# A change to a kernel

A Trainium2 kernel in Tile for eight cores. Each change is traced through the code before it is run; then its result is given, and at the end why.

## The inputs

From the reference program:

~~~python
D_MODEL = 1024
BATCH = 1
SEQ = 512
DEPTH = 1
CHUNK = 64
D_MIX = D_MODEL
D_LRU = D_MIX // 2
D_SGU = D_MIX - D_LRU
LRU_HEADS = 8
LRU_HEAD_DIM = D_LRU // LRU_HEADS
CONV_WIDTH = 4
LRU_C = 8.0
SGU_HEADS = 8
SGU_HEAD_DIM = D_SGU // SGU_HEADS
SGU_BLOCK = 128
N_GROUPS = 4
EXPERTS_PER_GROUP = 8
N_EXPERTS = N_GROUPS * EXPERTS_PER_GROUP
TOP_K = 2
D_EXPERT = D_MODEL // 2
MOE_BLOCK = 512
EPS = 1e-6
kernel_name = "hybrid_rglru_gmlp_hmoe_block"
_drawn_inputs = setup_float32
def setup_float32(seed: int = 0) -> dict:
    key = jax.random.key(0)
    ks = jax.random.split(key, 32)
    f32 = jnp.float32
    L = DEPTH
    nrm = lambda k, shape, scale: jax.random.normal(k, shape, f32) * scale
    gain = lambda k, shape: 1.0 + 0.01 * jax.random.normal(k, shape, f32)
    base = jax.random.uniform(ks[10], (L, D_LRU), f32, 0.9, 0.999) ** (1.0 / LRU_C)
    lru_lambda = jnp.log(base) - jnp.log1p(-base)
    return {
        "x": nrm(ks[0], (BATCH, SEQ, D_MODEL), 1.0),
        "c": nrm(ks[1], (BATCH, D_MODEL), 1.0),
        "ada_w": nrm(ks[2], (L, D_MODEL, 6 * D_MODEL), D_MODEL ** -0.5),
        "ada_b": nrm(ks[3], (L, 6 * D_MODEL), 0.01),
        "norm1_g": gain(ks[4], (L, D_MODEL)),
        "w_in": nrm(ks[5], (L, D_MODEL, 2 * D_MIX), D_MODEL ** -0.5),
        "conv_w": nrm(ks[6], (L, CONV_WIDTH, D_LRU), CONV_WIDTH ** -0.5),
        "conv_b": nrm(ks[7], (L, D_LRU), 0.01),
        "gate_a_w": nrm(ks[8], (L, LRU_HEADS, LRU_HEAD_DIM, LRU_HEAD_DIM), LRU_HEAD_DIM ** -0.5),
        "gate_a_b": nrm(ks[9], (L, D_LRU), 0.01),
        "gate_i_w": nrm(ks[11], (L, LRU_HEADS, LRU_HEAD_DIM, LRU_HEAD_DIM), LRU_HEAD_DIM ** -0.5),
        "gate_i_b": nrm(ks[12], (L, D_LRU), 0.01),
        "lru_lambda": lru_lambda,
        "sgu_ln_g": gain(ks[13], (L, D_SGU)),
        "sgu_ln_b": nrm(ks[14], (L, D_SGU), 0.01),
        "sgu_w": nrm(ks[15], (L, SGU_HEADS, SGU_BLOCK, SGU_BLOCK), SGU_BLOCK ** -0.5),
        "sgu_b": gain(ks[16], (L, SGU_HEADS, SGU_BLOCK)),
        "w_out": nrm(ks[17], (L, D_MIX, D_MODEL), D_MIX ** -0.5),
        "norm2_g": gain(ks[18], (L, D_MODEL)),
        "router_group_w": nrm(ks[19], (L, D_MODEL, N_GROUPS), D_MODEL ** -0.5),
        "router_group_b": nrm(ks[20], (L, N_GROUPS), 0.01),
        "router_expert_w": nrm(ks[21], (L, D_MODEL, N_EXPERTS), D_MODEL ** -0.5),
        "router_expert_b": nrm(ks[22], (L, N_EXPERTS), 0.01),
        "expert_w1": nrm(ks[23], (L, N_EXPERTS, D_MODEL, D_EXPERT), D_MODEL ** -0.5),
        "expert_w3": nrm(ks[24], (L, N_EXPERTS, D_MODEL, D_EXPERT), D_MODEL ** -0.5),
        "expert_w2": nrm(ks[25], (L, N_EXPERTS, D_EXPERT, D_MODEL), D_EXPERT ** -0.5),
        "final_g": gain(ks[26], (D_MODEL,)),
    }
def setup_float32(seed=0):
    import zlib
    import numpy as np
    out = dict(_drawn_inputs(seed))
    spreads = {}
    factors = {'norm1_g': 12.86,
     'conv_b': 28.624,
     'gate_a_b': 64.0,
     'gate_i_b': 195.792,
     'sgu_ln_g': 200.0,
     'sgu_ln_b': 200.0,
     'sgu_b': 64.0,
     'norm2_g': 35.219,
     'router_group_b': 29.417,
     'router_expert_b': 118.173,
     'final_g': 164.374}
    for name, (base, spread) in spreads.items():
        noise = np.random.default_rng([zlib.crc32(name.encode()), seed]).standard_normal(out[name].shape)
        drawn = base * np.exp(spread * noise) if base else spread * noise
        out[name] = __import__('jax').numpy.asarray(drawn.astype(out[name].dtype))
    for name, factor in factors.items():
        out[name] = (out[name] * factor).astype(out[name].dtype)
    return out
def setup_inputs():
    return {k: jnp.asarray(v).astype(jnp.bfloat16) for k, v in setup_float32(0).items()}
~~~

## The kernel

This version passes the check below. Parts that the changes do not touch are left out, as marked.

~~~python
import math
import concourse.bass as bass
from concourse import mybir
BF = mybir.dt.bfloat16
F32 = mybir.dt.float32
ACT = mybir.ActivationFunctionType
OP = mybir.AluOpType
AX = mybir.AxisListType
ENG = mybir.EngineType
EPS = 1e-6
CAP = 72
OFF = 128 - CAP
OV = 2 * CAP - 128
def input_shard_spec():
    ax = ("core_a", "core_b", "hbm")
    return {
        "expert_w1": (None, ax, None, None),
        "expert_w3": (None, ax, None, None),
        "expert_w2": (None, ax, None, None),
        "ada_w": (None, ax, None),
        "c": (None, ax),
        "gate_a_w": (None, ax, None, None),
        "gate_i_w": (None, ax, None, None),
        "sgu_w": (None, ax, None, None),
        "sgu_b": (None, ax, None),
        "conv_w": (None, None, ax),
        "conv_b": (None, ax),
        "gate_a_b": (None, ax),
        "gate_i_b": (None, ax),
        "lru_lambda": (None, ax),
        "sgu_ln_g": (None, ax),
        "sgu_ln_b": (None, ax),
    }
def kernel(tc, ins, outs):
    nc = tc.nc
    ins = {k: v[tuple(slice(None) for _ in v.shape)] for k, v in ins.items()}
    V, S, G, T = nc.vector, nc.scalar, nc.gpsimd, nc.tensor
    with tc.sbuf_pool(name="sb", bufs=1) as pool, tc.psum_pool(name="ps", bufs=8) as pp:
        def sb(name, shape, dt=F32, tag=None):
            return pool.tile(shape, dt, name=name, tag=tag or name)
        def bank(name, dt=F32):
            return pp.tile([128, 512 if dt == F32 else 1024], dt, name=name, tag="bank")
        loads = []
        def after(i, j):
            tc.add_manual_dep(i.ins, j.ins.name, mybir.DependencyInfo(mybir.DependencyClass.Sync, mybir.DependencyReason.DATA))
        def ld(out, in_, depth=None, eng=None):
            i = (eng or nc.sync).dma_start(out=out, in_=in_)
            if depth:
                if len(loads) >= depth:
                    after(i, loads[-depth])
                loads.append(i)
            return i
# ... lines 53 to 55 left out
        Yall = sb("Yall", [128, 8, 128], BF)
        h2a = [sb("h2a%d" % h, [128, 4, 512], BF) for h in range(2)]
        Wd = sb("Wd", [128, 4, 4])
        Yr = [sb("Yr%d" % h, [128, 4, 512], BF) for h in range(2)]
        outA_ = sb("outA", [128, 8, 512], BF)
        outA = [outA_[0:64], outA_[64:128]]
        with tc.collective(replica_groups=[list(range(8))],
                           shared_outs=[modA[:], modB[:], statA[:], Yall[:], h2a[0][:], h2a[1][:], Wd[:],
                                        Yr[0][:], Yr[1][:], outA_[:]],
                           sems=12) as cc, \
                tc.manual_schedule(engines={ENG.SP, ENG.PE, ENG.Activation, ENG.DVE, ENG.Pool}):
            def send(i, dst, src, rep=None, rea=None, sizes=None):
                kw = dict(repeat=rep) if rep else dict(rearrange=rea)
                if sizes:
                    kw["sizes"] = sizes
                return cc.remote_dma_broadcast_einops(dst, src, remote_sem=cc.sems[i], **kw)
            def got(i, inc, dst):
                cc.wait_inc(cc.sems[i], inc, acquire=[dst])
            ccol = sb("ccol", [128, 1], BF)
            ld(ccol[:], ins["c"].rearrange("a p -> p a"))
            ada = sb("ada", [128, 6144], BF)
            ld(ada[:, 0:2048], ins["ada_w"][0][:, 0:2048])
            pidS = nc.sync.partition_id()
            xt = sb("xt", [128, 4, 1024], BF)
            xv = ins["x"][0].rearrange("(n p) d -> p n d", p=128)
            ld(xt[:, 0:2], xv[:, 0:2])
            vecs = sb("vecs", [65, 128], BF)
            chv = sb("chv", [8, 64], BF)
# ... lines 84 to 88 left out
            def small():
                def l(out, in_):
                    ld(out, in_, eng=nc.scalar)
                l(vecs[0:48], ins["ada_b"][0].rearrange("(m p) -> m p", p=128))
                l(vecs[48:56], ins["norm1_g"][0].rearrange("(m p) -> m p", p=128))
                l(vecs[56:64], ins["norm2_g"][0].rearrange("(m p) -> m p", p=128))
                l(vecs[64:65], ins["sgu_b"][0])
            def small2():
                def l(out, in_):
                    ld(out, in_, eng=nc.gpsimd)
                l(chv[0:4], ins["conv_w"][0])
                for i, n in enumerate(("conv_b", "gate_a_b", "gate_i_b", "lru_lambda")):
                    l(chv[4 + i:5 + i], ins[n])
                l(gw[:, 0], ins["gate_a_w"][0, 0])
                l(gw[:, 1], ins["gate_i_w"][0, 0])
                l(sguw[:], ins["sgu_w"][0, 0])
                l(lngb[:, 0], ins["sgu_ln_g"].broadcast_to([128, 64]))
                l(lngb[:, 1], ins["sgu_ln_b"].broadcast_to([128, 64]))
                l(wr[:, :, 0:4], ins["router_group_w"][0].rearrange("(k p) g -> p k g", p=128))
                l(wr[:, :, 4:36], ins["router_expert_w"][0].rearrange("(k p) g -> p k g", p=128))
                l(rb[:, 0:4], ins["router_group_b"].broadcast_to([64, 4]))
                l(rb[:, 4:36], ins["router_expert_b"].broadcast_to([64, 32]))
            win = sb("win", [128, 8, 4, 64], BF)
            wv = ins["w_in"][0].rearrange("(k p) (q c) -> p k q c", p=128, q=4)
            lw = [ld(win[:, k], wv[:, k, :, bass.ds(pidS * 64, 64)]) for k in range(8)]
            ld(xt[:, 2:4], xv[:, 2:4])
            D = 4
            for i in range(4):
                ld(ada[:, 2048 + 1024 * i:3072 + 1024 * i], ins["ada_w"][0][:, 2048 + 1024 * i:3072 + 1024 * i], D)
            wout = sb("wout", [128, 8, 1024], BF)
            for rr in range(4):
                for h in range(2):
                    wo = ins["w_out"][0, 512 * h:512 * h + 512].rearrange("(r c) d -> c r d", c=64)
                    ld(wout[64 * h:64 * h + 64, 2 * rr:2 * rr + 2], wo[:, 2 * rr:2 * rr + 2], D)
            w1, w3, w2 = {}, {}, {}
            def loadw(e, tag1, tag3, gate=None):
                for dst, name, tag in ((w1, "w1", tag1), (w3, "w3", tag3)):
                    t = sb("%s_%d" % (name, e), [128, 8, 512], BF, tag=tag)
                    src = ins["expert_" + name][0, e].rearrange("(k p) f -> p k f", p=128)
                    for i in range(4):
                        ld(t[:, 2 * i:2 * i + 2], src[:, 2 * i:2 * i + 2], D)
                    dst[e] = t
            for e in range(3):
                loadw(e, "w1_%d" % e, "w3_%d" % e)
            wz = sb("wz", [128, 512], BF)
            V.memset(wz[:], 0.0)
            pw = bank("warm")
            def warm(n):
                for i in range(n):
                    T.matmul(pw[:], wz[:, 0:128], wz[:], start=True, stop=True)
            warm(8)
            S.preload_act_table_set("natural_log_exp_and_others")
            th = sb("th", [128, 1])
            S.activation(th[:], ccol[:], ACT.Exp, scale=-1.0)
            small()
            idf = sb("idf", [128, 128])
            G.memset(idf[:], 0.0)
            G.affine_select(out=idf[:], in_=idf[:], compare_op=OP.not_equal, fill=1.0, base=0,
                            pattern=[[-1, 128]], channel_multiplier=1)
            mh = sb("mh", [128, 4])
            V.memset(mh[:], -0.5)
            cst = sb("cst", [128, 2])
            V.memset(cst[:, 0:1], EPS)
            V.memset(cst[:, 1:2], 0.25)
            onesb = sb("onesb", [128, 128], BF)
            V.memset(onesb[:], 1.0)
            selw = sb("selw", [128, 112], BF)
            V.memset(selw[:], 0.0)
            psuv = bank("psuv")
            V.memset(psuv[:], 0.0)
            trib = sb("trib", [128, 128], BF)
            G.affine_select(out=trib[:], in_=onesb[:], compare_op=OP.is_gt, fill=0.0, base=0,
                            pattern=[[1, 128]], channel_multiplier=-1)
            iof = sb("iof", [128, 4, CAP], tag="P")
            iot = sb("iot", [128, 4, CAP], BF)
            iov = sb("iov", [128, 4, OV])
            for e in range(2):
                G.iota(iof[:, e::2], pattern=[[0, 2], [1 - 2 * e, CAP]], base=-256 + e * (CAP - 1), channel_multiplier=0, allow_small_or_imprecise_dtypes=True)
                G.iota(iov[:, e::2], pattern=[[0, 2], [1 - 2 * e, OV]], base=CAP - 1 if e else OFF, channel_multiplier=0, allow_small_or_imprecise_dtypes=True)
            G.tensor_copy(iot[:], iof[:])
            idb = sb("idb", [128, 128], BF)
            V.tensor_copy(idb[:], idf[:])
            sel16 = sb("sel16", [128, 16])
            V.tensor_reduce(out=sel16[:], in_=idf[:].rearrange("p (a b) -> p b a", b=16), axis=AX.X, op=OP.add)
            V.tensor_copy(selw[:, 48:64], sel16[:])
            V.tensor_scalar(th[:], th[:], 1.0, None, OP.add)
            V.reciprocal(th[:], th[:])
            cond2 = sb("cond2", [128, 2], BF)
            V.tensor_mul(cond2[:, 0:1], th[:], ccol[:])
            V.scalar_tensor_tensor(cond2[:, 1:2], th[:], ccol[:], cond2[:, 0:1], OP.mult, OP.subtract)
            psmA = bank("psmA")
            for m in range(16):
                im = T.matmul(psmA[:, 2 * m:2 * m + 2], ada[:, 128 * m:128 * m + 128], cond2[:], start=True, stop=True)
                if m == 0:
                    after(lw[2], im)
            partA = sb("partA", [128, 16])
            V.tensor_reduce(out=partA[:], in_=psmA[:, 0:32].rearrange("p (m t) -> p m t", t=2), axis=AX.X, op=OP.add)
            incA = send(0, modA[:], partA[:], rep="R p f -> S p R f")
            small2()
            warm(3)
            xT = sb("xT", [128, 8, 512], BF)
            ssq = sb("ssq", [128, 4])
            rstd = sb("rstd", [128, 4])
            junk = sb("junk", [128, 1024], BF)
            wp2 = sb("wp2", [128, 1024], BF, tag="hs")
            def turnx(nn, k, eng):
                pst = bank("pst", BF)
                for kk in range(2):
                    for n in range(2):
                        T.transpose(pst[:, 256 * kk + 128 * n:256 * kk + 128 * n + 128],
                                    xt[:, 2 * nn + n, 128 * (k + kk):128 * (k + kk) + 128], idb[:])
                eng(xT[:, k:k + 2, 256 * nn:256 * nn + 256], pst[:, 0:512].rearrange("p (a b) -> p a b", a=2))
            def ssqx(nn, n, eng):
                a = ssq[:, 2 * nn + n:2 * nn + n + 1]
                if eng is V:
                    V.scalar_tensor_tensor(wp2[:], xt[:, 2 * nn + n], 1.0, xt[:, 2 * nn + n], OP.mult, OP.mult, accum_out=a)
                else:
                    S.activation(junk[:], xt[:, 2 * nn + n], ACT.Square, accum_out=a)
            def rstdx(nn):
                r = rstd[:, 2 * nn:2 * nn + 2]
                S.activation(r, ssq[:, 2 * nn:2 * nn + 2], ACT.Ln, scale=1.0 / 1024, bias=cst[:, 0:1])
                S.activation(r, r, ACT.Exp, scale=-0.5)
            for k in range(0, 8, 2):
                turnx(0, k, V.tensor_copy if k != 2 else S.copy)
            ssqx(0, 0, S)
            ssqx(0, 1, S)
            psv = bank("psv", BF)
            T.transpose(psv[:, 0:65], vecs[:], idb[0:65, 0:65])
            cv = sb("cv", [128, 65])
            V.tensor_copy(cv[:], psv[:, 0:65])
            warm(4)
            psv2 = bank("psv2", BF)
            ch = sb("ch", [64, 8])
            winf = win[:].rearrange("p k q c -> p k (q c)")
# ... lines 223 to 226 left out
            got(0, incA, modA[:])
            V.tensor_reduce(out=mA[:], in_=modA[:].rearrange("p r f -> p f r"), axis=AX.X, op=OP.add)
            V.tensor_add(mA[:], mA[:], cv[:, 0:16])
            V.scalar_tensor_tensor(sg1[:], mA[:, 8:16], 1.0, cv[:, 48:56], OP.add, OP.mult)
            def hi(k):
                if k < 3:
                    V.tensor_scalar(wp[:, 0, k], winf[:, k], sg1[:, k:k + 1], None, OP.mult)
                else:
                    S.activation(wp[:, 0, k], winf[:, k], ACT.Copy, scale=sg1[:, k:k + 1])
            def lo(k):
                V.scalar_tensor_tensor(wp[:, 1, k], winf[:, k], sg1[:, k:k + 1], wp[:, 0, k], OP.mult, OP.subtract)
            def uvmm(k, ns):
                for n in ns:
                    for hl in range(2):
                        T.matmul(psuv[:, 128 * n:128 * n + 128], xT[:, k, 128 * n:128 * n + 128], wp[:, hl, k, 128:256],
                                 start=False, stop=(k == 7 and hl == 1), skip_group_check=True)
            psz = [bank("psz%d" % hf) for hf in range(2)]
            def zmm(k, hf):
                for hl in range(2):
                    T.matmul(psz[hf][:, 0:256], wp[:, hl, k, 0:128], xT[:, k, 256 * hf:256 * hf + 256],
                             start=(k == 0 and hl == 0), stop=(k == 7 and hl == 1))
            psR = bank("psR")
            Rb = sb("Rb", [128, 512])
            def rmm(hf):
                for n in (2 * hf, 2 * hf + 1):
                    T.matmul(psR[:, 128 * n:128 * n + 128], rstd[:, n:n + 1].broadcast_to([128, 128]), idf[:], start=True, stop=True)
            hi(0)
            hi(1)
# ... lines 255 to 261 left out
            for k in range(8):
# ... lines 263 to 269 left out
                if k == 5:
                    T.transpose(psv2[0:64, 0:8], chv[:], idb[0:8, 0:8])
            S.copy(Rb[:, 0:256], psR[:, 0:256])
            V.tensor_copy(ch[:], psv2[0:64, 0:8])
            nsp = sb("nsp", [64, 1])
# ... lines 275 to 279 left out
            ssqx(1, 1, V)
            psb2 = bank("psb2")
            for o in (0, 2):
                for k in range(8):
                    T.matmul(psb2[:, 128 + o:130 + o], winf[:, k, 64 * o:64 * o + 128], sh1[:, k], start=(k == 0), stop=(k == 7))
            rstdx(1)
            bch = sb("bch", [128, 4])
            V.tensor_reduce(out=bch[:, 0:2], in_=psb2[:, 128:132].rearrange("p (a b) -> p a b", a=2), axis=AX.X, op=OP.add)
            swk = sb("swk", [64, 1])
            V.tensor_reduce(out=swk[:], in_=ch[:, 0:4], axis=AX.X, op=OP.add)
            V.tensor_scalar(bch[:, 2:3], bch[:, 0:1], -1.0, None, OP.mult)
            cbias = sb("cbias", [64, 1])
# ... lines 292 to 301 left out
            xc = sb("xc", [64, 512])
# ... lines 303 to 308 left out
            Y = sb("Y", [128, 8, 128], BF)
            Yv = Y[:].rearrange("p s (h t) -> p s h t", h=2)
            H = [slice(0, 256), slice(256, 512)]
            def conv(hf):
                c, o = H[hf], 256 * hf
                V.tensor_mul(q[:, 3 + o:259 + o], psz[hf][:, 0:256], Rb[:, c])
                if hf == 0:
                    turnx(1, 0, S.copy)
                    turnx(1, 2, S.copy)
                S.activation(xc[:, c], q[0:64, 3 + o:259 + o], ACT.Identity, scale=ch[:, 3:4], bias=cbias[:])
                for k in range(3):
                    V.scalar_tensor_tensor(xc[:, c], q[0:64, o + k:o + k + 256], ch[:, k:k + 1], xc[:, c], OP.mult, OP.add)
            def geluz(hf):
                c, o = H[hf], 256 * hf
                S.activation(gg[:, c], q[64:128, 3 + o:259 + o], ACT.Gelu_apprx_tanh, bias=bch[64:128, 0:1])
            psgt = [None, None]
            def gatemm(hf):
                c = H[hf]
                psgt[hf] = bank("psgate")
                T.matmul(psgt[hf][0:64, 0:256], gw[:, 0], xcb[:, c], start=True, stop=True)
                T.matmul(psgt[hf][0:64, 256:512], gw[:, 1], xcb[:, c], start=True, stop=True)
            def gatetanh(hf):
                c = H[hf]
                S.activation(tr[:, c], psgt[hf][0:64, 0:256], ACT.Tanh, scale=0.5, bias=hb[:, 0:1])
                S.activation(ti[:, c], psgt[hf][0:64, 256:512], ACT.Tanh, scale=0.5, bias=hb[:, 1:2])
# ... lines 334 to 354 left out
            U, W = slice(0, 64), slice(64, 128)
# ... lines 356 to 453 left out
            mB = sb("mB", [128, 32])
# ... lines 455 to 463 left out
            for k in range(8):
                for hl in range(2):
                    T.matmul(psrb[0:64, 0:36], mBh[:, 8 + k, hl:hl + 1].broadcast_to([128, 64]), wr[:, k],
                             start=(k == 0 and hl == 0), stop=(k == 7 and hl == 1))
            rbias = sb("rbias", [64, 36])
            V.tensor_add(rbias[:], psrb[0:64, 0:36], rb[:])
# ... lines 470 to 475 left out
            h2 = [sb("h2_%d" % h, [64, 512], BF) for h in range(2)]
            psx = [bank("psx%d" % pc) for pc in range(4)]
            pslg = bank("pslg")
            psh = bank("psh", BF)
            for pc in range(4):
                for m in (2 * pc, 2 * pc + 1):
                    for r in range(8):
                        for hl in range(2):
                            T.matmul(psx[pc][:, 64 * (m % 2):64 * (m % 2) + 64], wout[:, r, 128 * m:128 * m + 128],
                                     Yall[:, r, 64 * hl:64 * hl + 64], start=(r == 0 and hl == 0), stop=(r == 7 and hl == 1))
            for pc in range(5):
                ms = slice(2 * pc, 2 * pc + 2)
                if pc < 4:
                    for m in (2 * pc, 2 * pc + 1):
                        V.scalar_tensor_tensor(x2T[:, m], psx[pc][:, 64 * (m % 2):64 * (m % 2) + 64], mB[:, m:m + 1], xTo[:, m], OP.mult, OP.add)
                    for m in (2 * pc, 2 * pc + 1):
                        S.activation(tb[:, 0, m], x2T[:, m], ACT.Copy, scale=sg2[:, m:m + 1])
                    S.activation(sq[:, ms], x2T[:, ms], ACT.Square)
                if pc:
                    for m in (2 * pc - 2, 2 * pc - 1):
                        V.scalar_tensor_tensor(tb[:, 1, m], x2T[:, m], sg2[:, m:m + 1], tb[:, 0, m], OP.mult, OP.subtract)
                if pc < 4:
                    G.tensor_copy(x2b[:, 0, ms], x2T[:, ms])
                    G.tensor_sub(x2b[:, 1, ms], x2T[:, ms], x2b[:, 0, ms])
            for pc in range(4):
                for m in range(2 * pc, 2 * pc + 2):
                    T.matmul(pslg[0:64, 64:65], sq[:, m], onesb[:, 0:1], start=(m == 0), stop=(m == 7), skip_group_check=True)
                for m in range(2 * pc, 2 * pc + 2):
                    T.transpose(psh[0:64, 128 * m:128 * m + 128], tb[:, 0, m], idb[:])
                for k in range(2 * pc, 2 * pc + 2):
                    for hl in range(2):
                        T.matmul(pslg[0:64, 0:36], tb[:, hl, k], wr[:, k], start=False, stop=(k == 7 and hl == 1), skip_group_check=True)
            rs2 = sb("rs2", [64, 1])
            S.activation(rs2[:], pslg[0:64, 64:65], ACT.Ln, scale=1.0 / 1024, bias=cst[0:64, 0:1])
            S.activation(rs2[:], rs2[:], ACT.Exp, scale=-0.5)
            lg = sb("lg", [64, 36])
            V.scalar_tensor_tensor(lg[:], pslg[0:64, 0:36], rs2[:], rbias[:], OP.mult, OP.add)
            iH = S.activation(h2[0][:], psh[0:64, 0:512], ACT.Copy, scale=rs2[:])
            incH = [None, None]
            incH[0] = send(4, h2a[0][:], h2[0][:], rep="R (j p) f -> S (R p) j f", sizes=dict(p=16))
            loadw(3, "xT", "xt")
            w2[2] = sb("w2_2", [128, 4, 1024], BF)
            w2[3] = sb("w2_3", [128, 4, 1024], BF)
            w2[0] = sb("w2_0", [128, 4, 1024], BF, tag="ada")
            w2[1] = sb("w2_1", [128, 4, 1024], BF, tag="wout")
            fg = sb("fg", [64, 1024], BF)
            ld(fg[:], ins["final_g"].unsqueeze(0).broadcast_to([64, 1024]))
            for h in range(2):
                for e in (2, 3, 0, 1):
                    src = ins["expert_w2"][0, e].rearrange("(k p) f -> p k f", p=128)
                    for i in range(2):
                        ld(w2[e][:, 2 * i:2 * i + 2, 512 * h:512 * h + 512], src[:, 2 * i:2 * i + 2, 512 * h:512 * h + 512], D)
            psf = [bank("psf%d" % h) for h in range(3)]
            gm = sb("gm", [64, 1])
            V.tensor_reduce(out=gm[:], in_=lg[:, 0:4], axis=AX.X, op=OP.max)
            gsel = sb("gsel", [64, 4])
            V.tensor_scalar(gsel[:], lg[:, 0:4], gm[:], 1.0, OP.is_ge, OP.subtract)
            ml = sb("ml", [64, 4, 8])
            V.scalar_tensor_tensor(ml[:], gsel[:].unsqueeze(2).broadcast_to([64, 4, 8]), 1e30,
                                   lg[:, 4:36].rearrange("p (g e) -> p g e", g=4), OP.mult, OP.add)
            mlf = ml[:].rearrange("p g e -> p (g e)")
            ngm = sb("ngm", [64, 1])
            V.tensor_scalar(ngm[:], gm[:], -1.0, None, OP.mult)
            t8 = sb("t8", [64, 8])
            V.max(t8[:], mlf)
            eg = sb("eg", [64, 4])
            den = sb("den", [64, 1])
            S.activation(eg[:], lg[:, 0:4], ACT.Exp, bias=ngm[:], accum_out=den[:])
            nt1 = sb("nt1", [64, 1])
            V.tensor_scalar(nt1[:], t8[:, 0:1], -1.0, None, OP.mult)
            ex = sb("ex", [64, 32])
            S.activation(ex[:], mlf, ACT.Exp, bias=nt1[:])
            e2 = sb("e2", [64, 1])
            V.scalar_tensor_tensor(ex[:], mlf, t8[:, 1:2], ex[:], OP.is_ge, OP.mult, accum_out=e2[:])
            V.tensor_mul(den[:], e2[:], den[:])
            V.reciprocal(den[:], den[:])
            Ws = sb("Ws", [64, 8, 4])
            iW = V.tensor_scalar(Ws[:], ex[:].rearrange("p (s e) -> p s e", s=8), den[:], None, OP.mult)
            incW = send(6, Wd[:], Ws[:], rea="R (j p) S f -> S (R p) j f", sizes=dict(p=16))
            S.activation(h2[1][:], psh[0:64, 512:1024], ACT.Copy, scale=rs2[:])
            incH[1] = send(5, h2a[1][:], h2[1][:], rep="R (j p) f -> S (R p) j f", sizes=dict(p=16))
            S.preload_act_table_set("silu_and_others")
            after(loads[41], iH)
            after(loads[42], iW)
            for m in range(8):
                for hl in range(2):
                    for rows, p in ((slice(0, 64), 0),) if m < 4 else ((slice(0, 32), 1), (slice(32, 64), 2)):
                        T.matmul(psf[p][rows, 128 * (m % 4):128 * (m % 4) + 128], x2b[:, hl, m, rows], idb[:], start=(m % 4 == 0 and hl == 0), stop=False, skip_group_check=True)
            warm(14)
            got(6, incW, Wd[:])
            Mb = sb("Mb", [128, 4, 4], BF)
            V.tensor_scalar(Mb[:], Wd[:], 0.0, None, OP.is_gt)
            psp = bank("psp")
            Mf = Mb[:].rearrange("p j e -> p (j e)")
            T.matmul(psp[:, 0:16], trib[:], Mf, start=True, stop=False, skip_group_check=True)
            for j in range(3):
                T.matmul(psp[:, 4 * j + 4:16].rearrange("p (a b) -> p a b", b=4), onesb[:],
                         Mb[:, j:j + 1].broadcast_to([128, 3 - j, 4]), start=False, stop=(j == 2), skip_group_check=True)
            for j in range(4):
                T.matmul(psp[:, 16:20], onesb[:], Mb[:, j], start=False, stop=(j == 3), skip_group_check=True)
            pos = sb("pos", [128, 4, 4], BF)
            posf = pos[:].rearrange("p j e -> p (j e)")
            V.scalar_tensor_tensor(posf, Mf, -256.0, psp[:, 0:16], OP.mult, OP.add)
            P = sb("P", [128, 4, 4, CAP], BF)
            for j in range(4):
                V.tensor_tensor(P[:, j], iot[:], pos[:, j].unsqueeze(2).broadcast_to([128, 4, CAP]), OP.is_equal)
            msk = sb("msk", [128, 4, OV], BF)
            V.tensor_tensor(msk[:], iov[:], psp[:, 16:20].unsqueeze(2).broadcast_to([128, 4, OV]), OP.is_lt)
            Pw = sb("Pw", [128, 4, 2, 128], BF, tag="win")
            Po = sb("Po", [128, 4, 2, OV], BF)
            for j in range(4):
                Pv = P[:, j].rearrange("p (a b) c -> p a b c", b=2)
                Wv = Wd[:, j].rearrange("p (a b) -> p a b", b=2)
                G.tensor_mul(Pw[:, j, :, 0:CAP], Pv[:, :, 0], Wv[:, :, 0:1].broadcast_to([128, 2, CAP]))
                G.tensor_mul(Pw[:, j, :, CAP:128], Pv[:, :, 1, OV:CAP], Wv[:, :, 1:2].broadcast_to([128, 2, CAP - OV]))
                G.tensor_mul(Po[:, j], Pv[:, :, 1, 0:OV], Wv[:, :, 1:2].broadcast_to([128, 2, OV]))
                G.tensor_add(Pw[:, j, :, OFF:CAP], Pw[:, j, :, OFF:CAP], Po[:, j])
            def win_(e):
                o = 128 * (e // 2) + OFF * (e % 2)
                return slice(o, o + CAP)
            XT = sb("XT", [128, 8, 256], BF, tag="wp")
            def gath(k, j, psg):
                for e in range(4):
                    T.matmul(psg[:, win_(e)], h2a[k // 4][:, j, 128 * (k % 4):128 * (k % 4) + 128], P[:, j, e],
                             start=(j == 0 and e == 0), stop=(j == 3), skip_group_check=True)
            def gout(k, psg):
                if k % 2:
                    V.tensor_scalar(XT[:, k], psg[:, 0:256], mB[:, 8 + k:9 + k], None, OP.add)
                else:
                    S.activation(XT[:, k], psg[:, 0:256], ACT.Identity, bias=mB[:, 8 + k:9 + k])
            got(4, incH[0], h2a[0][:])
            pg = [bank("psg") for k in range(4)]
            for j in range(4):
                for k in range(4):
                    gath(k, j, pg[k])
            for k in range(4):
                gout(k, pg[k])
            got(5, incH[1], h2a[1][:])
            for k in range(4, 8):
                psg = bank("psg")
                for j in range(4):
                    gath(k, j, psg)
                gout(k, psg)
            at = [sb("at%d" % e, [128, 4, CAP], BF) for e in range(4)]
            for e in range(4):
                ps1 = bank("ps1")
                ps3 = bank("ps3")
                for w, ps in ((w1, ps1), (w3, ps3)):
                    for fc in range(4):
                        for k in range(8):
                            T.matmul(ps[:, CAP * fc:CAP * fc + CAP], w[e][:, k, 128 * fc:128 * fc + 128], XT[:, k, win_(e)],
                                     start=(k == 0), stop=(k == 7))
                if e == 0:
                    PT = sb("PT", [128, 2, 512], BF, tag="gg")
                    for s in range(2):
                        psT = bank("psT", BF)
                        for j in range(4):
                            T.transpose(psT[:, 128 * j:128 * j + 128], Pw[:, j, s], idb[:])
                        S.copy(PT[:, s], psT[:, 0:512])
                sl = sb("sl%d" % (e % 2), [128, 4, CAP], tag="xc" if e % 2 else "q")
                S.activation(sl[:].rearrange("p a b -> p (a b)"), ps1[:, 0:4 * CAP], ACT.Silu)
                ov = slice(OFF, CAP) if e % 2 == 0 else slice(0, OV)
                V.tensor_mul(sl[:, :, ov], sl[:, :, ov], msk[:, e].unsqueeze(1).broadcast_to([128, 4, OV]))
                V.tensor_mul(at[e][:].rearrange("p a b -> p (a b)"), sl[:].rearrange("p a b -> p (a b)"), ps3[:, 0:4 * CAP])
            S.preload_act_table_set("natural_log_exp_and_others")
            yT = sb("yT", [128, 8, 256], BF, tag="w1_0")
            ye = sb("ye", [128, 2, 1024], BF, tag="w3_0")
            Yp = [sb("Yp%d" % h, [128, 4, 512], BF, tag="w%d_1" % (1 + 2 * h)) for h in range(2)]
            def down(ms):
                for m in ms:
                    ps2 = bank("ps2")
                    for e in range(4):
                        for fc in range(4):
                            T.matmul(ps2[:, win_(e)], w2[e][:, fc, 128 * m:128 * m + 128], at[e][:, fc],
                                     start=(e == 0 and fc == 0), stop=(fc == 3), skip_group_check=True)
                    if m % 2:
                        V.tensor_scalar(yT[:, m], ps2[:, 0:256], mB[:, 24 + m:25 + m], None, OP.mult)
                    else:
                        S.activation(yT[:, m], ps2[:, 0:256], ACT.Copy, scale=mB[:, 24 + m:25 + m])
            def turn(h):
                for s in range(2):
                    pst2 = bank("pst2", BF)
                    for m in range(4):
                        T.transpose(pst2[:, 128 * m:128 * m + 128], yT[:, 4 * h + m, 128 * s:128 * s + 128], idb[:])
                    (V.tensor_copy if s % 2 else S.copy)(ye[:, s, 512 * h:512 * h + 512], pst2[:, 0:512])
            incR = [None, None, None]
            def comb(h, js):
                for j in js:
                    psc = bank("psc")
                    for s in range(2):
                        T.matmul(psc[:], PT[:, s, 128 * j:128 * j + 128], ye[:, s, 512 * h:512 * h + 512], start=(s == 0), stop=(s == 1))
                    if j == 3 and h == 1:
                        V.tensor_copy(Yp[h][:, j, 0:256], psc[:, 0:256])
                        S.copy(Yp[h][:, j, 256:512], psc[:, 256:512])
                    else:
                        (V.tensor_copy if j % 2 else S.copy)(Yp[h][:, j], psc[:])
                    if h == 1 and j % 2:
                        i = j // 2
                        incR[1 + i] = send(8 + 3 * i, Yr[1][:, 2 * i:2 * i + 2], Yp[1][:, 2 * i:2 * i + 2], rea="R (S p) j f -> S (R p) j f", sizes=dict(p=16))
                if h == 0 and j == 3:
                    incR[0] = send(7, Yr[0][:], Yp[0][:], rea="R (S p) j f -> S (R p) j f", sizes=dict(p=16))
            down(range(6))
            turn(0)
            down(range(6, 8))
            comb(0, (0, 1))
            turn(1)
            comb(0, (2, 3))
            comb(1, range(4))
            fs = sb("fs", [64, 4])
            xo = sb("xo", [64, 512], tag="mul")
            ob = sb("ob", [128, 512], BF)
            got(7, incR[0], Yr[0][:])
            for j in range(4):
                T.matmul(psf[0][0:64], selw[:, 48 - 16 * j:112 - 16 * j], Yr[0][:, j], start=False, stop=(j == 3), skip_group_check=True)
            S.activation(junk[0:64, 0:512], psf[0][0:64], ACT.Square, accum_out=fs[:, 0:1])
            V.tensor_mul(xo[:], psf[0][0:64], fg[:, 0:512])
            V.tensor_scalar(fs[:, 1:2], fs[:, 0:1], 1.0 / 1024, EPS, OP.mult, OP.add)
            incO = []
            R2 = [slice(0, 32), slice(32, 64)]
            for i in range(2):
                got(8 + 3 * i, incR[1 + i], Yr[1][:, 2 * i:2 * i + 2])
                for j in range(2):
                    T.matmul(psf[1 + i][R2[i]], selw[:, 48 - 16 * j:80 - 16 * j], Yr[1][:, 2 * i + j], start=False, stop=(j == 1), skip_group_check=True)
            for i in range(2):
                rows = R2[i]
                S.activation(junk[rows, 0:512], psf[1 + i][rows], ACT.Square, accum_out=fs[rows, 2:3])
                S.activation(fs[rows, 2:3], fs[rows, 2:3], ACT.Ln, scale=1.0 / 1024, bias=fs[rows, 1:2])
                S.activation(fs[rows, 2:3], fs[rows, 2:3], ACT.Exp, scale=-0.5)
                if i:
                    S.activation(ob[64:96], xo[rows], ACT.Copy, scale=fs[rows, 2:3])
                V.scalar_tensor_tensor(ob[64 * i + 32:64 * i + 64], psf[1 + i][rows], fs[rows, 2:3], fg[rows, 512:1024], OP.mult, OP.mult)
                if not i:
# ... lines 708 to 710 left out
            for i in range(2):
                got(9 + i, incO[i], outA[i])
                for h in range(2):
                    nc.sync.dma_start(out=ov[i, h], in_=outA_[64 * i + 32 * h:64 * i + 32 * h + 32])
~~~

## The check

Each version is built for the chip and then run in the instruction-level simulator with its race detector on. The run must end, and the outputs must be finite and agree with the reference within bounds. A version can fail by a data race, a semaphore race, a deadlock, NaN or inf, wrong values, a read of memory that it has not written, or a refusal by the build. The simulator fills memory that was never written with NaN and refuses most reads of bytes that still belong to an earlier tile. Tile gives a tile its slot at its first write; tiles of one tag take their slots in the order in which the code first writes them, while other ready work may be reordered; a deadlock over slots is found when the kernel is built. The race detector takes semaphore waits and drains, with what follows from them, as order. Queue order serves between TensorE's matmuls and transposes, except in the row-tile case below; on another engine it does not order a compute instruction's write after an earlier compute instruction's read, whatever the distance. It also counts as data races, when nothing orders them, two engines on one PSUM bank and 32-partition quadrant, reads included; two matmuls from different row tiles of one tiling mode into one bank and quadrant; and two Pool instructions in which different Q7 cores both read or both write the same 16 partitions, the cores being counted from each operand's start partition. A wait on an engine's compute instruction covers its earlier compute instructions. Most reads of SBUF or PSUM bytes last written under another tensor's name are refused, padding included.

## Change 1, to the kernel above

~~~diff
--- before.py
+++ after.py
@@ -11,6 +11,7 @@
 CAP = 72
 OFF = 128 - CAP
 OV = 2 * CAP - 128
+LIM = 40
 def input_shard_spec():
     ax = ("core_a", "core_b", "hbm")
     return {
@@ -166,6 +167,10 @@
                 G.iota(iof[:, e::2], pattern=[[0, 2], [1 - 2 * e, CAP]], base=-256 + e * (CAP - 1), channel_multiplier=0, allow_small_or_imprecise_dtypes=True)
                 G.iota(iov[:, e::2], pattern=[[0, 2], [1 - 2 * e, OV]], base=CAP - 1 if e else OFF, channel_multiplier=0, allow_small_or_imprecise_dtypes=True)
             G.tensor_copy(iot[:], iof[:])
+            io8 = sb("io8", [1, 8])
+            G.iota(io8[:], pattern=[[64, 8]], base=0, channel_multiplier=0, allow_small_or_imprecise_dtypes=True)
+            one8 = sb("one8", [1, 8])
+            V.memset(one8[:], 1.0)
             idb = sb("idb", [128, 128], BF)
             V.tensor_copy(idb[:], idf[:])
             sel16 = sb("sel16", [128, 16])
@@ -581,11 +586,28 @@
                 V.tensor_tensor(P[:, j], iot[:], pos[:, j].unsqueeze(2).broadcast_to([128, 4, CAP]), OP.is_equal)
             msk = sb("msk", [128, 4, OV], BF)
             V.tensor_tensor(msk[:], iov[:], psp[:, 16:20].unsqueeze(2).broadcast_to([128, 4, OV]), OP.is_lt)
+            cnt = sb("cnt", [128, 20])
+            V.tensor_copy(cnt[:], psp[:, 0:20])
+            lim = sb("lim", [128, 4])
+            for e in range(2):
+                V.tensor_scalar(lim[:, e::2], cnt[:, 17 - e:20:2], float(CAP), -1.0, OP.min, OP.mult)
+            V.tensor_scalar(lim[:], lim[:], 128.0, float(LIM), OP.add, OP.min)
+            kept = sb("kept", [128, 4, 4])
+            V.tensor_tensor(kept[:], cnt[:, 0:16].rearrange("p (j e) -> p j e", j=4), lim[:].unsqueeze(1).broadcast_to([128, 4, 4]), OP.is_lt)
+            Wm = sb("Wm", [128, 4, 4])
+            V.tensor_mul(Wm[:], Wd[:], kept[:])
+            over = sb("over", [128, 4])
+            V.tensor_sub(over[:], cnt[:, 16:20], lim[:])
+            nrf = sb("nrf", [1, 2])
+            V.tensor_reduce(out=nrf[:, 0:1], in_=over[0:1], axis=AX.X, op=OP.max)
+            V.scalar_tensor_tensor(io8[:], io8[:], nrf[:, 0:1], one8[:], OP.is_lt, OP.mult, accum_out=nrf[:, 1:2])
+            nri = sb("nri", [1, 1], mybir.dt.int32)
+            V.tensor_copy(nri[:], nrf[:, 1:2])
             Pw = sb("Pw", [128, 4, 2, 128], BF, tag="win")
             Po = sb("Po", [128, 4, 2, OV], BF)
             for j in range(4):
                 Pv = P[:, j].rearrange("p (a b) c -> p a b c", b=2)
-                Wv = Wd[:, j].rearrange("p (a b) -> p a b", b=2)
+                Wv = Wm[:, j].rearrange("p (a b) -> p a b", b=2)
                 G.tensor_mul(Pw[:, j, :, 0:CAP], Pv[:, :, 0], Wv[:, :, 0:1].broadcast_to([128, 2, CAP]))
                 G.tensor_mul(Pw[:, j, :, CAP:128], Pv[:, :, 1, OV:CAP], Wv[:, :, 1:2].broadcast_to([128, 2, CAP - OV]))
                 G.tensor_mul(Po[:, j], Pv[:, :, 1, 0:OV], Wv[:, :, 1:2].broadcast_to([128, 2, OV]))
@@ -637,9 +659,79 @@
                 ov = slice(OFF, CAP) if e % 2 == 0 else slice(0, OV)
                 V.tensor_mul(sl[:, :, ov], sl[:, :, ov], msk[:, e].unsqueeze(1).broadcast_to([128, 4, OV]))
                 V.tensor_mul(at[e][:].rearrange("p a b -> p (a b)"), sl[:].rearrange("p a b -> p (a b)"), ps3[:, 0:4 * CAP])
+            Yov = sb("Yov", [128, 4, 1024], BF, tag="w3_0")
+            for j in range(4):
+                G.memset(Yov[:, j], 0.0)
+            nr = nc.values_load(nri[0:1, 0:1], engines=(ENG.DVE, ENG.PE, ENG.Activation, ENG.Pool, ENG.SP), min_val=0, max_val=8)
+            with tc.If(nr > 0):
+                posx = sb("posx", [128, 4, 4])
+                io64 = sb("io64", [128, 64], tag="iov")
+                G.iota(io64[:], pattern=[[1, 64]], base=0, channel_multiplier=0, allow_small_or_imprecise_dtypes=True)
+                V.tensor_scalar(posx[:], Wd[:], 0.0, 1e6, OP.is_gt, OP.mult)
+                V.tensor_add(posx[:], posx[:], cnt[:, 0:16].rearrange("p (j e) -> p j e", j=4))
+                V.tensor_sub(posx[:], posx[:], lim[:].unsqueeze(1).broadcast_to([128, 4, 4]))
+                V.tensor_scalar(posx[:], posx[:], 1e6, None, OP.subtract)
+                fA = sb("fA", [128, 4096], BF, tag="xt")
+                fB = sb("fB", [128, 4096], BF, tag="w1_0")
+                PTf = sb("PTf", [128, 2, 512], BF, tag="w1_1")
+                wf = [sb("wf%d" % i, [128, 4096], BF, tag=t) for i, t in enumerate(("w1_2", "w3_2", "xT"))]
+                XTf = fA[:, 0:2048].rearrange("p (k c) -> p k c", k=8)
+                yTf = fA[:, 2048:4096].rearrange("p (k c) -> p k c", k=8)
+                yef = fB[:, 0:2048].rearrange("p (s d) -> p s d", s=2)
+                Pf = fB[:, 2048:3072].rearrange("p (j c) -> p j c", j=4)
+                Pwf = fB[:, 3072:4096].rearrange("p (j c) -> p j c", j=4)
+                slf = sb("slf", [128, 256], tag="q")
+                atf = sb("atf", [128, 256], BF, tag="xc")
+                with tc.For_i(0, nr, 1):
+                    for j in range(4):
+                        V.tensor_tensor(Pf[:, j].rearrange("p (e c) -> p e c", e=4), io64[:].unsqueeze(1).broadcast_to([128, 4, 64]),
+                                        posx[:, j].unsqueeze(2).broadcast_to([128, 4, 64]), OP.is_equal)
+                        V.tensor_tensor(Pwf[:, j].rearrange("p (e c) -> p e c", e=4), Pf[:, j].rearrange("p (e c) -> p e c", e=4),
+                                        Wd[:, j].unsqueeze(2).broadcast_to([128, 4, 64]), OP.mult)
+                    V.tensor_scalar(posx[:], posx[:], 64.0, None, OP.subtract)
+                    for k in range(8):
+                        pf = bank("pf")
+                        for j in range(4):
+                            T.matmul(pf[:, 0:256], h2a[k // 4][:, j, 128 * (k % 4):128 * (k % 4) + 128], Pf[:, j], start=(j == 0), stop=(j == 3))
+                        V.tensor_scalar(XTf[:, k], pf[:, 0:256], mB[:, 8 + k:9 + k], None, OP.add)
+                    for e in range(4):
+                        nc.sync.dma_start(out=wf[0][:].rearrange("p (k f) -> p k f", k=8), in_=ins["expert_w1"][0, e].rearrange("(k p) f -> p k f", p=128))
+                        nc.sync.dma_start(out=wf[1][:].rearrange("p (k f) -> p k f", k=8), in_=ins["expert_w3"][0, e].rearrange("(k p) f -> p k f", p=128))
+                        nc.sync.dma_start(out=wf[2][:].rearrange("p (k f) -> p k f", k=4), in_=ins["expert_w2"][0, e].rearrange("(k p) f -> p k f", p=128))
+                        pf1, pf3 = bank("pf1"), bank("pf3")
+                        for w, ps in ((wf[0], pf1), (wf[1], pf3)):
+                            for fc in range(4):
+                                for k in range(8):
+                                    T.matmul(ps[:, 64 * fc:64 * fc + 64], w[:, 512 * k + 128 * fc:512 * k + 128 * fc + 128], XTf[:, k, 64 * e:64 * e + 64],
+                                             start=(k == 0), stop=(k == 7))
+                        S.activation(slf[:], pf1[:, 0:256], ACT.Silu)
+                        V.tensor_mul(atf[:], slf[:], pf3[:, 0:256])
+                        for m in range(8):
+                            pf2 = bank("pf2")
+                            for fc in range(4):
+                                T.matmul(pf2[:, 0:64], wf[2][:, 1024 * fc + 128 * m:1024 * fc + 128 * m + 128], atf[:, 64 * fc:64 * fc + 64],
+                                         start=(fc == 0), stop=(fc == 3))
+                            V.tensor_scalar(yTf[:, m, 64 * e:64 * e + 64], pf2[:, 0:64], mB[:, 24 + m:25 + m], None, OP.mult)
+                    for s in range(2):
+                        for h in range(2):
+                            pt = bank("ptf", BF)
+                            for m in range(4):
+                                T.transpose(pt[:, 128 * m:128 * m + 128], yTf[:, 4 * h + m, 128 * s:128 * s + 128], idb[:])
+                            V.tensor_copy(yef[:, s, 512 * h:512 * h + 512], pt[:, 0:512])
+                        pt = bank("ptf", BF)
+                        for j in range(4):
+                            T.transpose(pt[:, 128 * j:128 * j + 128], Pwf[:, j, 128 * s:128 * s + 128], idb[:])
+                        V.tensor_copy(PTf[:, s], pt[:, 0:512])
+                    for j in range(4):
+                        for h in range(2):
+                            pc = bank("pcf")
+                            for s in range(2):
+                                T.matmul(pc[:], PTf[:, s, 128 * j:128 * j + 128], yef[:, s, 512 * h:512 * h + 512], start=(s == 0), stop=(s == 1))
+                            V.tensor_add(Yov[:, j, 512 * h:512 * h + 512], Yov[:, j, 512 * h:512 * h + 512], pc[:])
             S.preload_act_table_set("natural_log_exp_and_others")
-            yT = sb("yT", [128, 8, 256], BF, tag="w1_0")
-            ye = sb("ye", [128, 2, 1024], BF, tag="w3_0")
+            yy = sb("yy", [128, 4096], BF, tag="w1_0")
+            yT = yy[:, 0:2048].rearrange("p (k c) -> p k c", k=8)
+            ye = yy[:, 2048:4096].rearrange("p (s d) -> p s d", s=2)
             Yp = [sb("Yp%d" % h, [128, 4, 512], BF, tag="w%d_1" % (1 + 2 * h)) for h in range(2)]
             def down(ms):
                 for m in ms:
@@ -657,18 +749,14 @@
                     pst2 = bank("pst2", BF)
                     for m in range(4):
                         T.transpose(pst2[:, 128 * m:128 * m + 128], yT[:, 4 * h + m, 128 * s:128 * s + 128], idb[:])
-                    (V.tensor_copy if s % 2 else S.copy)(ye[:, s, 512 * h:512 * h + 512], pst2[:, 0:512])
+                    (V.tensor_copy if s % 2 and not h else S.copy)(ye[:, s, 512 * h:512 * h + 512], pst2[:, 0:512])
             incR = [None, None, None]
             def comb(h, js):
                 for j in js:
                     psc = bank("psc")
                     for s in range(2):
                         T.matmul(psc[:], PT[:, s, 128 * j:128 * j + 128], ye[:, s, 512 * h:512 * h + 512], start=(s == 0), stop=(s == 1))
-                    if j == 3 and h == 1:
-                        V.tensor_copy(Yp[h][:, j, 0:256], psc[:, 0:256])
-                        S.copy(Yp[h][:, j, 256:512], psc[:, 256:512])
-                    else:
-                        (V.tensor_copy if j % 2 else S.copy)(Yp[h][:, j], psc[:])
+                    V.tensor_add(Yp[h][:, j], psc[:], Yov[:, j, 512 * h:512 * h + 512])
                     if h == 1 and j % 2:
                         i = j // 2
                         incR[1 + i] = send(8 + 3 * i, Yr[1][:, 2 * i:2 * i + 2], Yp[1][:, 2 * i:2 * i + 2], rea="R (S p) j f -> S (R p) j f", sizes=dict(p=16))
~~~

### Trace

1. The diff, hunk by hunk.
   - `LIM = 40` is a constant.
   - `io8` [1,8] (Pool iota, step 64) and `one8` [1,8] (VectorE memset) are new tags.
   - `cnt`, `lim`, `kept`, `Wm`, `over`, `nrf`, `nri` are small new tiles. `Wv` now comes from `Wm`.
   - `Yov` [128,4,1024] BF takes tag `w3_0`. `nr` is loaded on five engines. `tc.If` and `tc.For_i` hold an overflow pass on tags `iov`, `xt`, `w1_0`, `w1_1`, `w1_2`, `w3_2`, `xT`, `q`, `xc` and on `bank` tiles.
   - `yT` and `ye` become halves of `yy` in `w1_0`.
   - `turn` moves one evacuation to ScalarE for h=1. `comb` evacuates with `V.tensor_add` of `psc` and `Yov`.

2. `io8` and `one8`. The iota gives 0,64,...,448. The in-place VectorE operation later reads `io8`, `one8` and `nrf[:, 0:1]`, all on partition 0. Each is written in full first: iota, memset, `tensor_reduce`. Its comparison, `mult`, `accum_out` form is the one that makes `e2`, there with `is_ge`. Tile adds the Pool-to-VectorE wait.

3. `cnt` copies `psp[:, 0:20]`. Are all twenty columns written? Columns 0:16 come from the `trib` matmul plus prefixes, and 16:20 from four `onesb` matmuls. `trib` keeps column minus partition above 0, so `cnt[:, 0:16]` is the zero-based position and 16:20 the total, on every partition. One PSUM input to VectorE is legal.

4. `lim`. For e=0, `17 - e:20:2` is columns 17,19, written to `lim` 0,2. For e=1 it is 16,18, written to 1,3. So `lim` is minus min(partner, 72), then min(128 - that, 40). The first term is at least 56, so `lim` is 40 everywhere. `kept` is position < 40. `over` is total - 40. A maximum of 10 gives one `io8` entry (0) below it, so `nr` = 1; a maximum of 0 or less gives 0; 512 - 40 = 472 gives 8, equal to `max_val=8`.

5. Do the main path and the overflow path share or drop a token? Main weights are `Wd*kept`, so slots at 40 and above carry weight 0. In the loop a selected token has `posx` = 1e6 + pos - 40 - 1e6 = pos - 40, exact in fp32. An unselected one is near -1e6 and matches no slot. Trip 0 matches pos 40..103, trip 1 after subtracting 64 matches 104..167, trip 7 matches 488..551. Each token lands once. For j=0..3 the mask and weights use the same `Wd`. The split is exact.

6. Unkept slots in the main path: a slot in 56..71 may hold tokens of two experts, but `P` entries are 0/1, `sl` stays finite, and the weight is 0 for both. No NaN arises by multiplication with zero. `Pw` from `Wm` is written by Pool after VectorE; Tile orders it.

7. Tags. `Yov` is 4*1024*2 = 8192 bytes, like `w3[0]` (8*512*2 = 8192). Its first write, a Pool memset, comes after all `w3[0]` reads in the expert loop. `fA` in `xt` follows `w3[3]`; `fB` in `w1_0` follows `w1[0]`; `wf` in `w1_2`, `w3_2`, `xT` follow `w1[2]`, `w3[2]`, `w1[3]`, all read before the If. `PTf` in `w1_1` follows `w1[1]`. `io64` needs 256 bytes and `iov` had 4*16*4 = 256, last read by `msk`. `slf` (1024 bytes) and `atf` (512) follow `sl0`,`sl2` and `sl1`,`sl3`, which are at most 1152 bytes, so the tag maximum is unchanged. First writes follow code order, so no slot cycle shows.

8. Live tiles around the If: `at`, `PT`, `w2[0..3]` (tags `ada`, `wout`, `w2_2`, `w2_3`), `mB`, `h2a`. Does any new tile reuse one? `PT` is in `gg`; the overflow uses none of these tags. `Yp0` in `w1_1` and `Yp1` in `w3_1` come later than `PTf`. `Yov` keeps `w3_0`, and the old `ye` there has moved to `yy`, so no second owner remains.

9. Padding of uninitialised bytes: `XTf` 8*256 = 2048 columns fully written for k=0..7. `yTf` is written for m=0..7 at 64e for e=0..3, all 256. `Pf` and `Pwf` fill 4*256 = 1024 columns each. `yef` is filled by s,h and `PTf` by s. `slf`, `atf` fill 256. Transposes read only written columns. Empty slots hold `mB` values, finite.

10. PSUM. `psf` holds three of eight slots across the pass with open accumulations. Could a `start=True` in the loop clear their bits? The Trainium skill's PSUM page limits the clearing to the matmul's own bank, and the loop's tiles have other banks. Demand inside: `pf1`, `pf3`, plus one `pf2` rotates through five free slots. The four `fc` groups of `pf1` run one after another, each finished before the next start, with disjoint columns. Every group is closed.

11. Loop body engines. Trip 0: `wf` DMAs on SP, PE reads, VectorE and ScalarE evacuate. At e=1 the DMA overwrites `wf[0]` after PE reads at e=0; Tile tracks that write-after-read. At the back edge, the default loop drains and barriers, so trip 1's `wf`, `Pf` and `posx` writes follow trip 0. Silu runs with the set preloaded; the natural-log preload stands after the If.

12. Do cores with different `nr` hang each other? The loop contains no `got` or `send`. A faster core may write `Yr` and raise `cc.sems[7]` meanwhile, which this core waits on later. The barrier is over the engines of one core. The register load waits on `nri` only.

13. If the branch is skipped, is `yy` still ordered after `w1[0]` readers? The `down` evacuation follows its own PE matmul, which reads `at` and queues behind the expert matmuls; TensorE matmuls complete in order. Closed by that chain.

14. `yy`: `yT` columns 0:2048 and `ye` 2048:4096 are disjoint views under one name, each written before `turn` and `comb` read it. `comb` has one PSUM and one SBUF input, legal. `Yov` is zeroed for all j before either path. The removed two-engine copy at j=3 leaves `Yp` fully written by VectorE, which `send` then reads. bf16 sums into `Yov` add one small rounding.

15. New small tags add only a few hundred bytes. Lines left out do not decide any step. How the manual schedule treats the If and loop is the residual doubt. The riskiest new access is `wf` refilled inside the loop while the previous expert's reads drain, closed by Tile's dependencies and the back-edge barrier. No fault was found, so the run is expected to end with right values.

Verdict before the run: it passes the check (chance of passing: 71 in 100).

### Result

The version deadlocked.

~~~text
concourse.bass_interp.DeadlockException: Deadlock detected!
Tile pf_1600 (needed by I-1563, BassTileConditionalBlock from kernel.py::666) is waiting for a slot of tag 'bank' of pool 'ps' (bufs=8); only 3 of that tag's slots are held (by psf0_976, psf1_977, psf2_978), but this control-flow block can't start until as many are free as its body uses.
If the tiles on a line above must be live at the same time, raise bufs= for their tag or give some of them another tag.
Core 0, ins I-2192, InstLoadActFuncSet from kernel.py::731 deadlocked waiting for instruction I-1563, BassTileConditionalBlock from kernel.py::666 to start in instruction I-2192
Core 0, ins I-2197, InstMatmult from kernel.py::741 deadlocked waiting for instruction I-1563, BassTileConditionalBlock from kernel.py::666 to start in instruction I-2197
Core 0, ins I-2197, InstMatmult from kernel.py::741 deadlocked waiting for instruction I-2189, InstMatmult from kernel.py::729 to start in instruction I-2197
Core 0, ins I-2198, InstMatmult from kernel.py::741 deadlocked waiting for instruction I-2197, InstMatmult from kernel.py::741 to start in instruction I-2198
Core 0, ins I-2198, InstMatmult from kernel.py::741 deadlocked waiting for instruction I-2189, InstMatmult from kernel.py::729 to start in instruction I-2198
Core 0, ins I-2199, InstMatmult from kernel.py::741 deadlocked waiting for instruction I-2198, InstMatmult from kernel.py::741 to start in instruction I-2199
Core 0, ins I-2201, InstMatmult from kernel.py::741 deadlocked waiting for instruction I-2200, 
~~~

## Trying a fix

The first message line names I-1563, the `tc.If` block at kernel.py::666: `pf_1600` lacks a slot of `bank`, 3 of 8 being held by psf0_976, psf1_977 and psf2_978. Those tiles carry x2 until the final Yr matmuls, so they cannot be released first. Five slots are free, but the body makes 8 `pf`, 8 `pf1`/`pf3`, 32 `pf2`, 6 `ptf` and 8 `pcf` tiles, 62 in all. Its use exceeds five, and, as the message puts it, this block can't start until as many are free as its body uses. Step 10 took `pf2` to rotate through the five. I-2192, I-2197 and the rest wait behind the block; the output is cut after I-2200. The added `bank` calls in the loop set it off. The repair can bound the body's use; four reused tiles do so and leave `psf` open.

~~~diff
--- before.py
+++ after.py
@@ -684,4 +684,6 @@
                 atf = sb("atf", [128, 256], BF, tag="xc")
                 with tc.For_i(0, nr, 1):
+                    fb = [bank("fb%d" % i) for i in range(3)]
+                    pt = bank("ptf", BF)
                     for j in range(4):
                         V.tensor_tensor(Pf[:, j].rearrange("p (e c) -> p e c", e=4), io64[:].unsqueeze(1).broadcast_to([128, 4, 64]),
@@ -691,5 +693,5 @@
                     V.tensor_scalar(posx[:], posx[:], 64.0, None, OP.subtract)
                     for k in range(8):
-                        pf = bank("pf")
+                        pf = fb[k % 3]
                         for j in range(4):
                             T.matmul(pf[:, 0:256], h2a[k // 4][:, j, 128 * (k % 4):128 * (k % 4) + 128], Pf[:, j], start=(j == 0), stop=(j == 3))
@@ -699,5 +701,5 @@
                         nc.sync.dma_start(out=wf[1][:].rearrange("p (k f) -> p k f", k=8), in_=ins["expert_w3"][0, e].rearrange("(k p) f -> p k f", p=128))
                         nc.sync.dma_start(out=wf[2][:].rearrange("p (k f) -> p k f", k=4), in_=ins["expert_w2"][0, e].rearrange("(k p) f -> p k f", p=128))
-                        pf1, pf3 = bank("pf1"), bank("pf3")
+                        pf1, pf3 = fb[0], fb[1]
                         for w, ps in ((wf[0], pf1), (wf[1], pf3)):
                             for fc in range(4):
@@ -708,5 +710,5 @@
                         V.tensor_mul(atf[:], slf[:], pf3[:, 0:256])
                         for m in range(8):
-                            pf2 = bank("pf2")
+                            pf2 = fb[2]
                             for fc in range(4):
                                 T.matmul(pf2[:, 0:64], wf[2][:, 1024 * fc + 128 * m:1024 * fc + 128 * m + 128], atf[:, 64 * fc:64 * fc + 64],
@@ -715,9 +717,7 @@
                     for s in range(2):
                         for h in range(2):
-                            pt = bank("ptf", BF)
                             for m in range(4):
                                 T.transpose(pt[:, 128 * m:128 * m + 128], yTf[:, 4 * h + m, 128 * s:128 * s + 128], idb[:])
                             V.tensor_copy(yef[:, s, 512 * h:512 * h + 512], pt[:, 0:512])
-                        pt = bank("ptf", BF)
                         for j in range(4):
                             T.transpose(pt[:, 128 * j:128 * j + 128], Pwf[:, j, 128 * s:128 * s + 128], idb[:])
@@ -725,5 +725,5 @@
                     for j in range(4):
                         for h in range(2):
-                            pc = bank("pcf")
+                            pc = fb[h]
                             for s in range(2):
                                 T.matmul(pc[:], PTf[:, s, 128 * j:128 * j + 128], yef[:, s, 512 * h:512 * h + 512], start=(s == 0), stop=(s == 1))
~~~

The body now names three fp32 tiles and one bf16 tile, so it needs at most four of the five free slots. Each group is closed and evacuated before its tile is rewritten, and Tile orders those accesses between engines within the tile. The other tags in the block hold one tile each, with earlier users finished. The remaining risk is that the deadlock hid a fault in running the conditional loop, such as a register or race problem; that keeps the chance below certainty. Chance of passing: 77 in 100.

The patched version passed the check.

The run confirms that the block can start with four `bank` tiles in its body, and that the outputs agree with the reference within the check's bounds; the patched version was not run on a chip. The printed output does not show whether `nr` was above 0 on any core, so it does not show that the overflow pass itself was run. The patch cures the fault for the check. Each `pf2` group now waits until `fb[2]` is evacuated. "Each group is closed and evacuated before its tile is rewritten" is false for `pf1` and `pf3`: their four `fc` groups share one later evacuation, at disjoint columns.

## Why change 1 failed

The deciding rule comes from the message: a control-flow block "can't start until as many are free as its body uses". The number reserved for the body is not printed. Before the change no If or loop stood between the first write of `psf` and its last readers, so the other `bank` tiles only rotated through the remaining slots in straight-line code.

On a chip. The build stops while the instructions are being ordered, so no program exists and nothing reaches a chip.

The trace in hindsight. Step 10 went wrong: "`pf1`, `pf3`, plus one `pf2` rotates through five free slots." It assumed that slots are recycled inside the block as in straight-line code, so that only simultaneously live tiles count. It had correctly found that `psf` keeps three of eight, but it never counted the body's `bank` calls, nor asked what the block needs free before its first instruction.

The printed lines show both sides: `psf` is opened before the If and finished after it, and `bank("pf")`, `bank("pf2")` and `bank("pcf")` stand inside loops inside the If. Tile schedules an If as one discrete unit, which was reason to test its demand at entry.

Step 7's "no slot cycle shows" looked only at SBUF tags, and step 15 left the If as "residual doubt" without any count. The arithmetic on `lim`, `over` and `posx` in steps 4 and 5 holds on recount, and the patched version, which keeps those lines, passed.

To carry over. When code that allocates tiles of a rotating tag is put inside a Tile If or loop while other tiles of that tag stay live across the block, compare what the whole body takes of that tag with `bufs` minus the slots held by tiles live across the block; recycling inside the body should not be assumed to lower that demand.
